# A change to a kernel

A Trainium2 kernel in raw Bass. Each change is traced through the code before it is run; then its result is given, and at the end why.

## The inputs

From the reference program:

~~~python
D_MODEL = 1024
BATCH = 1
SEQ = 1024
DEPTH = 1
GRID_W = 64
CTX_LEN = 256
EPS = 1e-6
CONV_CH = 256
CONV_WIDTH = 31
GDN_HEADS = 4
GDN_DK = 64
GDN_DV = 64
GDN_WIDTH = GDN_HEADS * GDN_DV
GDN_QKV = 2 * GDN_HEADS * GDN_DK + GDN_WIDTH
SHORT_CONV = 5
GDN_CHUNK = 64
HEAD_DIM = 64
ATTN_Q_HEADS = 8
ATTN_KV_HEADS = 2
ATTN_GROUP = ATTN_Q_HEADS // ATTN_KV_HEADS
ATTN_WIDTH = ATTN_Q_HEADS * HEAD_DIM
Q_BLOCK = 128
ROPE_THETA = 10000.0
MIX_WIDTH = CONV_CH + GDN_WIDTH + ATTN_WIDTH
N_GROUPS = 4
EXPERTS_PER_GROUP = 8
N_EXPERTS = N_GROUPS * EXPERTS_PER_GROUP
TOP_K = 2
D_EXPERT = 512
MOE_BLOCK = 128
IN_SIZES = (GDN_QKV, 2 * GDN_HEADS, 2 * GDN_HEADS,
            ATTN_KV_HEADS * HEAD_DIM, ATTN_KV_HEADS * HEAD_DIM,
            CONV_CH, CONV_CH, GDN_WIDTH, ATTN_WIDTH)
CTX_STATE_COLS = GDN_QKV + 4 * GDN_HEADS + 2 * ATTN_KV_HEADS * HEAD_DIM
D_IN = CTX_STATE_COLS + 2 * CONV_CH + GDN_WIDTH + ATTN_WIDTH
kernel_name = "hybrid_conv_deltanet_gqa_hmoe_dit"
~~~

The reference program's inputs, by name, type and shape:

~~~text
x: float32 [1, 1024, 1024]
c: float32 [1, 1024]
ctx: float32 [1, 256, 1024]
c_ctx: float32 [1024]
mod_w: float32 [1, 1024, 6144]
mod_b: float32 [1, 6144]
norm1_g: float32 [1, 1024]
norm2_g: float32 [1, 1024]
w_in: float32 [1, 1024, 2320]
conv_dw_w: float32 [1, 31, 256]
conv_dw_b: float32 [1, 256]
conv_ln_g: float32 [1, 256]
conv_ln_b: float32 [1, 256]
conv_pw_w: float32 [1, 256, 256]
conv_pw_b: float32 [1, 256]
gdn_conv_w: float32 [1, 5, 768]
gdn_a_log: float32 [1, 2, 4]
gdn_dt_bias: float32 [1, 2, 4]
gdn_norm_g: float32 [1, 64]
attn_q_norm_g: float32 [1, 64]
attn_k_norm_g: float32 [1, 64]
w_out: float32 [1, 1024, 1024]
router_group_w: float32 [1, 1024, 4]
router_group_b: float32 [1, 4]
router_expert_w: float32 [1, 1024, 32]
router_expert_b: float32 [1, 32]
expert_w_gate: float32 [1, 32, 1024, 512]
expert_w_up: float32 [1, 32, 1024, 512]
expert_w_down: float32 [1, 32, 512, 1024]
final_norm_g: float32 [1024]
~~~

## The kernel

This version passes the check below. Parts that the changes do not touch are left out, as marked.

~~~python
from contextlib import ExitStack
import concourse.bass as bass
from concourse import mybir
F32 = mybir.dt.float32
F32R = mybir.dt.float32r
I32 = mybir.dt.int32
U32 = mybir.dt.uint32
ALU = mybir.AluOpType
ACT = mybir.ActivationFunctionType
AX = mybir.AxisListType
P = 128
D = 1024
KT = D // P
L, LC = 1024, 256
NT, NCT = L // P, LC // P
# ... lines 16 to 25 left out
def constants():
# ... lines 27 to 35 left out
    row = np.repeat(np.arange(L // 64), 64).astype(np.float32)
# ... lines 37 to 47 left out
def trunk(nc, x, c, ctx_in, c_ctx, mod_w, mod_b, norm1_g, norm2_g, w_in,
# ... lines 49 to 53 left out
    with ctx:
        live = []
        def sem(name):
            live.append(nc.alloc_semaphore(name))
            return live[-1]
# ... lines 59 to 64 left out
        arena = ctx.enter_context(nc.sbuf_tensor("arena", [P, CUT], F32))
        small = ctx.enter_context(nc.sbuf_tensor("small", [P, ALL - CUT], F32))
        psum = ctx.enter_context(nc.psum_tensor("psum", [P, 8, 512], F32))
        def at(kb, *dims, dt=F32):
            n = 1
            for d in dims:
                n *= d
            o = int(kb * 256)
            v = arena[:, o:o + n] if o < CUT else small[:, o - CUT:o - CUT + n]
            if dt != F32:
                v = v.bitcast(dt)
            if len(dims) == 2:
                v = v.rearrange("p (a b) -> p a b", a=dims[0])
            elif len(dims) == 3:
                v = v.rearrange("p (a b c) -> p a b c", a=dims[0], b=dims[1])
            elif len(dims) == 4:
                v = v.rearrange("p (a b c d) -> p a b c d", a=dims[0], b=dims[1], c=dims[2])
            return v
# ... lines 83 to 108 left out
        ident = at(199.75, P)
# ... lines 110 to 114 left out
        ssq, rstd = at(o + .375, 16), at(o + .4375, 16)
        epst = at(o + .5, 1)
# ... lines 117 to 126 left out
        NX = 19 + NE + 5
        xn_dram = nc.dram_tensor("normed_rows", (L, D), F32).ap()
        y_dram = nc.dram_tensor("expert_out", (NX * P, D), F32).ap()
        gate_dram = nc.dram_tensor("gate_rows", (2, D), F32).ap()
        s_small, s_id = sem("s_small"), sem("s_id")
        s_x = [sem(f"s_x{i}") for i in range(TA)]
        s_w12, s_w12b, s_wkv, s_w3, s_modb = sem("s_w12"), sem("s_w12b"), sem("s_wkv"), sem("s_w3"), sem("s_modb")
        s_ring = [sem(f"s_ring{i}") for i in range(3)]
        s_pads, s_cs = sem("s_pads"), sem("s_cs")
        s_slice, s_modrow, s_cols, s_colv = sem("s_slice"), sem("s_modrow"), sem("s_cols"), sem("s_colv")
        s_gates = sem("s_gates")
        s_ssq, s_std, s_rstd, s_xn = sem("s_ssq"), sem("s_std"), sem("s_rstd"), sem("s_xn")
        s_pj, s_pja, s_pjd = sem("s_pj"), sem("s_pja"), sem("s_pjd")
        s_tap, s_tapt, s_tapv, s_col, s_gain, s_rope = (sem("s_" + n) for n in ("tap", "tapt", "tapv", "col", "gain", "rope"))
        s_pad2, s_sc, s_silu, s_conv = (sem("s_" + n) for n in ("pad2", "sc", "silu", "conv"))
        s_kv, s_ssk, s_stdk, s_kn = (sem("s_" + n) for n in ("kv", "ssk", "stdk", "kn"))
        s_sqp, s_ssq2, s_std2, s_rec, s_vq, s_pq = (sem("s_" + n) for n in ("sqp", "ssq2", "std2", "rec", "vq", "pq"))
        s_ones, s_mean, s_xc, s_sqc, s_var, s_lstd, s_lrec, s_ln, s_hc = (
            sem("s_" + n) for n in ("ones", "mean", "xc", "sqc", "var", "lstd", "lrec", "ln", "hc"))
# ... lines 146 to 159 left out
        s2_kt, s2_ktv, s2_ktl, s2_zo, s2_zk, s2_zero, s2_idr = (
            sem("s2_" + n) for n in ("kt", "ktv", "ktl", "zo", "zk", "zero", "idr"))
        s2_t, s2_qt, s2_a, s2_nm, s2_row, s2_rowv = (sem("s2_" + n) for n in ("t", "qt", "a", "nm", "row", "rowv"))
        s2_hi, s2_qs, s2_hi2, s2_qs2 = sem("s2_hi"), sem("s2_qs"), sem("s2_hi2"), sem("s2_qs2")
        s2_zrow, s2_fill, s2_pw = sem("s2_zrow"), sem("s2_fill"), sem("s2_pw")
        s2_st, s2_exp, s2_pv, s2_first, s2_add, s2_den, s2_rec, s2_o = (
            sem("s2_" + n) for n in ("st", "exp", "pv", "first", "add", "den", "rec", "o"))
        s2_part = sem("s2_part")
        s2_pwm, s2_out, s2_ev = sem("s2_pwm"), sem("s2_out"), sem("s2_ev")
# ... lines 169 to 200 left out
        def evac_jobs(eng, me, n0, n1):
            for n in range(n0, n1):
# ... lines 203 to 210 left out
                if kind == "xT":
                    a0, na = GROUPS[i]
                    w = 1 if i == 0 else 0
                    dst, src = hT[:, j, a0 * P:(a0 + na) * P], b[:, 0:na * P]
                    if e == "A":
                        nc.scalar.activation(dst, src, ACT.Identity, bias=colB1[:, j, w:w + 1],
                                             scale=colA1[:, j, w:w + 1]).then_inc(done, 1)
# ... lines 218 to 231 left out
                if kind == "qkv":
                    t0, nt = CHUNKS[j]
                    o = 2 + t0 + (4 if j else 0)
                    dst, src = qkvT[:, i, o:o + nt], b[:, 0:nt]
                elif kind == "kv":
                    nc.scalar.activation(ab[:, i, :], b[:, 0:16], ACT.Copy)
                    dst, src = kvtok[:, i, :], b[:, 16:272]
# ... lines 239 to 241 left out
                elif kind == "q":
# ... lines 243 to 245 left out
                    dst, src = qtok[:, i, :], b
                if e == "A":
                    nc.scalar.activation(dst, src, ACT.Copy).then_inc(done, 1)
                else:
                    nc.vector.tensor_copy(dst, src).then_inc(done, 1)
# ... lines 251 to 286 left out
        def split_queries(eng, e, n, hi, split, before_):
            hh, h = divmod(n, QH)
            src, dst = qn[:, hh * 4:hh * 4 + 4, h, :], q_hl[n % 4]
            if n >= 4:
                eng.wait_ge(s2_row, n - 3)
            e.tensor_copy(dst[:, :, 0:64], src).then_inc(hi, 1)
            eng.wait_ge(hi, before_ + 1)
            e.tensor_tensor(dst[:, :, 64:128], src, dst[:, :, 0:64], ALU.subtract).then_inc(split, 1)
# ... lines 295 to 345 left out
        def _(sp):
            sp.dma_start(ident, cst[:, 0:P]).then_inc(s_id, 16)
# ... lines 348 to 395 left out
        def _(pool):
            nc.gpsimd.memset(eps_h[:, 0:1], EPS)
            nc.gpsimd.memset(eps_h[:, 1:2], 64 * EPS)
            nc.gpsimd.memset(epst, EPS).then_inc(s_pads, 1)
# ... lines 400 to 437 left out
        def _(act):
# ... lines 439 to 441 left out
            for a in range(TA):
# ... lines 443 to 445 left out
                nc.scalar.activation(at(194.75, D), xin[:, a, :], ACT.Square,
                                     accum_out=ssq[:, a:a + 1]).then_inc(s_ssq, 1)
                if a in (1, 5, 9):
# ... lines 449 to 451 left out
                    nc.scalar.activation(rstd[:, a0:a0 + na], ssq[:, a0:a0 + na], ACT.Sqrt, bias=epst,
                                         scale=1.0 / D).then_inc(s_std, 1)
# ... lines 454 to 467 left out
            nc.scalar.activation(idr, ident, ACT.Copy).then_inc(s2_idr, 1)
            act.wait_ge(s_ssk, 1)
            nc.scalar.activation(ssh[:, 64:84], ssh[:, 64:84], ACT.Sqrt, bias=eps_h[:, 0:1], scale=1.0 / HD).then_inc(s_stdk, 1)
# ... lines 471 to 476 left out
            for t in range(NT):
# ... lines 478 to 480 left out
                nc.scalar.activation(v, v, ACT.Sqrt, bias=eps_h[:, 1:2], scale=1.0).then_inc(s_std2, 1)
                if t == 0:
                    for hh in range(2):
                        act.wait_ge(s_var, hh + 1)
                        nc.scalar.activation(lstd[hh], psum[:, 2 * hh, :], ACT.Sqrt, bias=eps_h[:, 0:1]).then_inc(s_lstd, 1)
# ... lines 486 to 488 left out
            for m in range(2):
                nc.scalar.activation(cacc[:, m], cacc[:, m], ACT.Silu,
                                     bias=ccol[:, 2, m:m + 1], scale=ccol[:, 1, m:m + 1]).then_inc(s_hc, 1)
# ... lines 492 to 501 left out
        def _(dve):
# ... lines 503 to 528 left out
            for g, (a0, na) in enumerate(GROUPS):
                dve.wait_ge(s_std, g + 1)
                nc.vector.reciprocal(rstd[:, a0:a0 + na], rstd[:, a0:a0 + na]).then_inc(s_rstd, 1)
                dve.wait_ge(s_rstd, g + 1)
                for a in range(a0, a0 + na):
                    nc.vector.tensor_scalar(xin[:, a, :], xin[:, a, :], rstd[:, a:a + 1], None, ALU.mult).then_inc(s_xn, 1)
# ... lines 535 to 588 left out
            def layer_norm(hh):
                dve.wait_ge(s_lstd, hh + 1)
                nc.vector.reciprocal(lstd[hh], lstd[hh]).then_inc(s_lrec, 1)
# ... lines 592 to 623 left out
            for t in range(NT):
# ... lines 625 to 632 left out
                nc.vector.reciprocal(rsh[:, 8 * t:8 * t + 8], ssh[:, 8 * t:8 * t + 8]).then_inc(s_rec, 1)
# ... lines 634 to 654 left out
        def _(pe):
# ... lines 656 to 663 left out
            def mod_columns(g):
# ... lines 665 to 669 left out
                for h in {0: (0, 1), 1: (1,), 2: (0,)}[g]:
                    for k in range(KT):
                        o = (h * KT + k) * 2
                        row = modrow[0:2, h * D:(h + 1) * D]
                        cols = row[:, k * P:(k + 1) * P] if g == 0 else row[:, k::KT]
# ... lines 675 to 782 left out
        def _(sp):
            sp.dma_start(wpw, conv_pw_w.rearrange("a (k p) n -> p (a k) n", p=P)).then_inc(s2_pw, 16)
            sp.wait_ge(s2_zrow, 1)
            sp.dma_start(y_dram.rearrange("(p b) (a n) -> p (b a) n", p=P, n=256),
                         zrow.unsqueeze(1).broadcast_to([P, NX * D // 256, 256])).then_inc(s2_fill, 16)
            sp.wait_ge(s2_pw, 16)
            sp.wait_ge(s2_fill, 16)
        @b2.gpsimd
        def _(pool):
            nc.gpsimd.memset(zrow, 0.0).then_inc(s2_zrow, 1)
            for p in range(PAIRS):
                for j in range(3, KTL):
                    for b in range(2):
                        k = 2 * (KTL - 3) * p + 2 * (j - 3) + b
                        pool.wait_ge(s2_exp, order2(p, j, b) + 1)
                        if j == 3:
                            pool.wait_ge(s2_first, 2 * p + b + 1)
                        else:
                            pool.wait_ge(s2_add, k - 1)
                        nc.gpsimd.tensor_tensor(acc[:, p % 2, b], acc[:, p % 2, b], pT[:, order2(p, j, b) % 8], ALU.add
                                                ).then_inc(s2_add, 1)
                    if p + 2 < PAIRS and j in (4, 6):
                        n = heads_of(p + 2)[j == 6]
                        split_queries(pool, nc.gpsimd, n, s2_hi2, s2_qs2, n - SPLIT_DVE)
        @b2.vector
        def _(dve):
# ... lines 809 to 818 left out
            def inverse(p, half_):
# ... lines 820 to 824 left out
                nc.vector.reciprocal(inv[:, c_], psum[:, MISC, c_]).then_inc(s2_rec, 1)
# ... lines 826 to 848 left out
        def _(act):
# ... lines 850 to 864 left out
            for p in range(PAIRS):
                more = p + 1 < PAIRS
                for jj in range(KTL // 2):
# ... lines 868 to 880 left out
                    if p < 4 and jj == 4:
                        m, hh = p % 2, p // 2
                        act.wait_ge(s2_pwm, p + 1)
                        nc.scalar.activation(convT[:, m, hh * 512:(hh + 1) * 512], psum[:, MISC, :], ACT.Identity,
                                             bias=ccol[:, 3, m:m + 1]).then_inc(s2_out, 1)
# ... lines 886 to 1018 left out
        def sems(names):
            return (sem("s3_" + n) for n in names.split())
        s3_cst, s3_row, s3_one, s3_clear = sems("cst row one clear")
# ... lines 1022 to 1027 left out
        s3_low = [sem("s3_low0"), sem("s3_low1")]
        s3_sys, s3_base, s3_back, s3_inv = ([sem(f"s3_{n}{g}") for g in range(2)] for n in ("sys", "base", "back", "inv"))
# ... lines 1030 to 1038 left out
        def half(c_):
# ... lines 1040 to 1158 left out
        def _(act):
# ... lines 1160 to 1177 left out
            nc.scalar.activation(gy, gy, ACT.Ln, bias=1.0).then_inc(s3_abs, 1)
# ... lines 1179 to 1183 left out
            nc.scalar.activation(v[:, :, 1], v[:, :, 1], ACT.Sqrt, bias=e2[:, 0:1], scale=1.0).then_inc(s3_stdn, 1)
# ... lines 1185 to 1194 left out
            def decayed(t):
# ... lines 1196 to 1198 left out
                nc.scalar.activation(decay[:, t % 2], decay[:, t % 2], ACT.Exp, scale=-1.0).then_inc(s3_D, 1)
# ... lines 1200 to 1213 left out
            def merged(t, level):
                act.wait_ge(s3_WT, 2 * t + 1 + level)
                for c_ in range(2):
                    last = nc.scalar.activation(WT_[half(c_), t % 2], bank(4 * (t % 2) + c_)[half(c_)], ACT.Copy)
                last.then_inc(s3_WTv, 1)
            def corner(t):
                act.wait_ge(s3_R32, t + 1)
                for c_ in range(2):
                    r = slice(64 * c_ + 32, 64 * c_ + 64)
                    last = nc.scalar.activation(X_all[r, t, 4:8, 0:32], bank(4 * (t % 2) + 2 + c_)[r, 4:8, 0:32], ACT.Copy)
                last.then_inc(s3_T1, 1)
            def outputs(t):
# ... lines 1226 to 1229 left out
                for c_ in range(2):
                    last = nc.scalar.activation(wT_all[:, t, :, half(c_)], bank(b0 + c_)[:, 0:4], ACT.Copy)
# ... lines 1232 to 1246 left out
        def _(dve):
# ... lines 1248 to 1331 left out
            chain(nc.vector.reciprocal(ssn, ssn))
# ... lines 1333 to 1351 left out
            def inverse(t):
                b0 = 4 * (t % 2)
                dve.wait_ge(s3_RT, t + 1)
                for c_ in range(2):
                    r = half(c_)
# ... lines 1357 to 1359 left out
                for c_ in range(2):
                    r = half(c_)
                    last = nc.vector.tensor_tensor(X_all[r, t], X_all[r, t], bank(b0 + 2 + c_)[r], ALU.add)
                last.then_inc(s3_X, 1)
            def corner(t):
                dve.wait_ge(s3_R32, t + 1)
                for c_ in range(2):
                    r = slice(64 * c_, 64 * c_ + 32)
                    last = nc.vector.tensor_copy(XT_all[r, t, 0:4, 32:64], bank(4 * (t % 2) + 2 + c_)[r, 0:4, 32:64])
                last.then_inc(s3_T0, 1)
            def outputs(t):
                dve.wait_ge(s3_u, t + 1)
                for c_ in range(2):
                    r = half(c_)
# ... lines 1374 to 1382 left out
        def _(pe):
            for t in range(TA):
# ... lines 1385 to 1388 left out
                for m in range(4):
                    last = nc.tensor.transpose(psum[:, 2 * t % 4, m * P:(m + 1) * P], qkvT[:, m, o:o + P], ident)
                last.then_inc(s3_tr, 1)
                for m in range(2):
                    last = nc.tensor.transpose(psum[:, (2 * t + 1) % 4, m * P:(m + 1) * P], qkvT[:, 4 + m, o:o + P], ident)
# ... lines 1394 to 1401 left out
            for c_ in range(2):
                r = half(c_)
                for d in range(2):
                    last = nc.tensor.matmul(psum[half(d), 5 + 2 * c_, 256:256 + TA * NH].rearrange("p (t h) -> p t h", h=NH),
                                            onesf[r, 0:64], gx[r, :, d], start=True, stop=True)
            last.then_inc(s3_pre, 1)
            def transposed(t):
# ... lines 1409 to 1414 left out
                for a in range(2 if lat(t) else 1):
                    for m in range(2):
                        v = tok[:, t, 1 - a].rearrange("p h d -> p (h d)")[:, m * P:(m + 1) * P]
                        i = 2 * a + m
                        nc.tensor.transpose(psum[:, 0, i * P:(i + 1) * P], v, ident)
                pe.wait_ge(s3_kb, t + 1)
                for i in range(4):
                    last = nc.tensor.transpose(psum[:, 1, i * P:(i + 1) * P],
                                               kb[:, 2 * i:2 * i + 2].rearrange("p h n -> p (h n)"), ident)
# ... lines 1424 to 1430 left out
            def gram(t):
# ... lines 1432 to 1435 left out
                for d in range(2):
                    for hh in range(2):
                        for c_ in range(2):
                            for hp in range(2):
                                k_, b_ = kT[half(hp), hh, half(c_)], bT[half(hp), 2 * d + hh, half(c_)]
                                lhs, rhs = (b_, k_) if d == 0 else (k_, b_)
                                n = 2 * d + hh
                                last = nc.tensor.matmul(psum[half(c_), 2 + hp, n * HD:(n + 1) * HD], lhs, rhs,
# ... lines 1444 to 1452 left out
                for hh in range(2):
                    for c_ in range(2):
                        for hp in range(2):
                            last = nc.tensor.matmul(psum[half(c_), 4 + hp, hh * HD:(hh + 1) * HD],
                                                    kT[half(hp), hh, half(c_)], kT[half(hp), 2 + hh, half(c_)],
# ... lines 1458 to 1466 left out
            def blocks(b, t, lhs, rhs, which=range(8)):
                for a in which:
                    for c_ in range(2):
                        r = half(c_)
# ... lines 1471 to 1504 left out
            def outputs(t):
# ... lines 1506 to 1511 left out
                for d in range(2):
                    for h in range(NH):
                        for c_ in range(2):
                            r = half(c_)
                            last = nc.tensor.matmul(psum[half(d), b0 + c_, h * HD:(h + 1) * HD], kvb[r, d, h, 0:64],
                                                    inverse_t(d, h, r), start=True, stop=True)
                last.then_inc(s3_w, 1)
                if lat(t):
                    pe.wait_ge(s3_qg, t + 1 - NCT)
                    for h in range(NH):
                        o = 256 + h % 2 * P
                        last = nc.tensor.transpose(psum[:, b0 + h // 2, o:o + P], qg[:, h].rearrange("p d n -> p (d n)"), ident)
                    last.then_inc(s3_qgt, 1)
                for d in range(2):
                    for h in range(NH):
                        for c_ in range(2):
                            r = half(c_)
# ... lines 1529 to 1542 left out
        third.close()
# ... lines 1544 to 1547 left out
        x1 = at(65, NT, D)
# ... lines 1549 to 1554 left out
        fourth = ExitStack()
        b4 = fourth.enter_context(nc.Block())
        def sems4(names):
            return (sem("s4_" + n) for n in names.split())
# ... lines 1559 to 1561 left out
        s4_v, s4_oss, s4_std, s4_y, s4_yt, s4_yv, s4_mm, s4_ev, s4_res = sems4("v oss std y yt yv mm ev res")
        s4_ssq, s4_rms, s4_rrms, s4_xn = sems4("ssq rms rrms xn")
        @b4.sync
        def _(sp):
            for k in range(KT):
                sp.dma_start(wo[k], w_out[0, k * P:(k + 1) * P, :]).then_inc(s4_wo, 16)
            sp.wait_ge(s4_o, 2 * 16)
            sp.wait_ge(s4_S, 2 * STEPS)
            sp.dma_start(gate1, drow(gate_dram[0:1, :])).then_inc(s4_g1, 16)
            sp.dma_start(xr, x.rearrange("a (t p) n -> p (a t) n", p=P)).then_inc(s4_x, 16)
        @b4.gpsimd
        def _(pool):
            nc.gpsimd.memset(S_, 0.0).then_inc(s4_zero, 1)
            for i in range(STEPS):
                for d in range(2):
                    t, c_ = chunk_of(i, d)
                    r = slice(64 * c_, 64 * c_ + 64)
                    rd = slice(64 * d, 64 * d + 64)
                    n = 2 * i + d
                    if n:
                        pool.wait_ge(s4_kd, n)
                    if i >= 2:
                        pool.wait_ge(s4_up, 2 * (i - 2) + d + 1)
                        if d == 0:
                            pool.wait_ge(s4_up, 2 * (i - 2) + 2)
                    nc.gpsimd.tensor_tensor(kd[r, i % 2], tok[r, t, 1], heads(ekd[r, t, d]), ALU.mult).then_inc(s4_kd, 1)
                if i:
                    pool.wait_ge(s4_S, 2 * i)
                else:
                    pool.wait_ge(s4_zero, 1)
                pool.wait_ge(s4_kd, 2 * i + 2)
                for d in range(2):
                    t, c_ = chunk_of(i, d)
                    rd = slice(64 * d, 64 * d + 64)
                    if d:
                        pool.wait_ge(s4_Sg, 2 * i + 1)
                    nc.gpsimd.tensor_tensor(Sg[rd], S_[rd, i % 2], heads(glb[rd, c_, t]), ALU.mult).then_inc(s4_Sg, 1)
        @b4.scalar
        def _(act):
            for i in range(4, STEPS):
                for d in range(2):
                    t, c_ = chunk_of(i, d)
                    r = slice(64 * c_, 64 * c_ + 64)
                    n = 2 * (i - 4) + d
                    act.wait_ge(s4_o1, n + 1)
                    if n >= 4:
                        act.wait_ge(s4_o, n - 2 if d == 0 else n - 3)
                    nc.scalar.activation(o1s[r, i % 2].rearrange("p h n -> p (h n)"), psum[r, 4 + d, 0:256], ACT.Copy
                                         ).then_inc(s4_o1c, 1)
            act.wait_ge(s4_oss, 1)
            nc.scalar.activation(oss, oss, ACT.Sqrt, bias=epst, scale=1.0 / HD).then_inc(s4_std, 1)
            for n in range(4):
                m, hh = divmod(n, 2)
                act.wait_ge(s4_yt, n + 1)
                nc.scalar.activation(gdnT[:, m, hh * 512:(hh + 1) * 512], psum[:, n, :], ACT.Copy).then_inc(s4_yv, 1)
            for t in range(NT):
                act.wait_ge(s4_res, 2 * t + 2)
                if t:
                    act.wait_ge(s4_ssq, t)
                nc.scalar.activation(psum[:, 0:2, :].rearrange("p a n -> p (a n)"), x1[:, t], ACT.Square,
                                     accum_out=ssq[:, t:t + 1]).then_inc(s4_ssq, 1)
                act.wait_ge(s4_ssq, t + 1)
                nc.scalar.activation(rstd[:, t:t + 1], ssq[:, t:t + 1], ACT.Sqrt, bias=epst, scale=1.0 / D
                                     ).then_inc(s4_rms, 1)
        @b4.vector
        def _(dve):
# ... lines 1628 to 1631 left out
            for i in range(STEPS):
                for d in range(2):
                    t, c_ = chunk_of(i, d)
                    r = slice(64 * c_, 64 * c_ + 64)
# ... lines 1636 to 1643 left out
                for d in range(2):
                    t, c_ = chunk_of(i, d)
                    rd = slice(64 * d, 64 * d + 64)
# ... lines 1647 to 1655 left out
                if i >= 4:
                    for d in range(2):
                        t, c_ = chunk_of(i, d)
                        r = slice(64 * c_, 64 * c_ + 64)
# ... lines 1660 to 1670 left out
            chain(nc.vector.reciprocal(oss, oss))
# ... lines 1672 to 1677 left out
            def normalise(t):
                dve.wait_ge(s4_rms, t + 1)
                nc.vector.reciprocal(rstd[:, t:t + 1], rstd[:, t:t + 1]).then_inc(s4_rrms, 1)
# ... lines 1681 to 1683 left out
                nc.vector.tensor_scalar(xn[t], x1[:, t], rstd[:, t:t + 1], None, ALU.mult).then_inc(s4_xn, 1)
            for n in range(2 * NT):
                t, hh = divmod(n, 2)
                cols = slice(hh * 512, (hh + 1) * 512)
                dve.wait_ge(s4_mm, n + 1)
                nc.vector.tensor_tensor(x1[:, t, cols], psum[:, 4 + n % 4, :], gate1[:, cols], ALU.mult).then_inc(s4_ev, 1)
                dve.wait_ge(s4_ev, n + 1)
                nc.vector.tensor_tensor(x1[:, t, cols], x1[:, t, cols], xr[:, t, cols], ALU.add).then_inc(s4_res, 1)
# ... lines 1692 to 1695 left out
        def _(pe):
            pe.wait_ge(s4_zero, 1)
            for i in range(STEPS):
                for d in range(2):
                    t, c_ = chunk_of(i, d)
                    r, rd = slice(64 * c_, 64 * c_ + 64), slice(64 * d, 64 * d + 64)
# ... lines 1702 to 1708 left out
                if i >= 4:
                    for d in range(2):
                        t, c_ = chunk_of(i, d)
                        r, rd = slice(64 * c_, 64 * c_ + 64), slice(64 * d, 64 * d + 64)
# ... lines 1713 to 1718 left out
                for d in range(2):
                    t, c_ = chunk_of(i, d)
                    r, rd = slice(64 * c_, 64 * c_ + 64), slice(64 * d, 64 * d + 64)
# ... lines 1722 to 1729 left out
                if i >= 4:
                    for d in range(2):
                        t, c_ = chunk_of(i, d)
                        r = slice(64 * c_, 64 * c_ + 64)
# ... lines 1734 to 1753 left out
            for n in range(4):
                m, hh = divmod(n, 2)
                for t in range(4):
                    last = nc.tensor.transpose(psum[:, n, t * P:(t + 1) * P],
                                               otok[:, hh * 4 + t, 2 * m:2 * m + 2].rearrange("p h n -> p (h n)"), ident)
# ... lines 1759 to 1765 left out
        fourth.close()
# ... lines 1767 to 1781 left out
        NS = len(STEPS6)
        SHARED = {s for s in range(1, NS) if STEPS6[s] == STEPS6[s - 1]}
# ... lines 1784 to 1805 left out
        before = at(172, NT + 1, NE)
# ... lines 1807 to 1821 left out
        slot1, slot2 = at(202.75, NT, dt=I32), at(202.875, NT, dt=I32)
        exs, loop_e, loop_n = at(203, NE, dt=I32), at(203.25, NE + 1, dt=I32), at(203.5, 1, dt=I32)
        spill_e = at(203.53125, SPILL, dt=I32)
        NB = NX
        table, loop_rows, loop_mark = at(193, NB, dt=I32), at(193.5, 1, dt=I32), at(193.75, NE + 3)
# ... lines 1827 to 1834 left out
        fifth = ExitStack()
        b5 = fifth.enter_context(nc.Block())
        def sems5(names):
            return (sem("s5_" + n) for n in names.split())
# ... lines 1839 to 1841 left out
        s5_sel, s5_rank, s5_slot, s5_ord = sems5("sel rank slot ord")
# ... lines 1843 to 1848 left out
        s6_w = [sem(f"s6_w{i}") for i in range(NR)]
        s6_G, s6_U, s6_D = sem("s6_G"), sem("s6_U"), sem("s6_D")
        s6_xg, s6_col = sem("s6_xg"), sem("s6_col")
# ... lines 1852 to 1854 left out
        done6 = {"G": s6_G, "U": s6_U, "D": s6_D}
        from6 = {"G": gw, "U": uw, "D": dw}
        order6 = []
        for s in range(NS):
# ... lines 1859 to 1861 left out
        place6 = {k: (i % NR, i // NR + 1, order6[i - NR] if i >= NR else None) for i, k in enumerate(order6)}
        def last_use(s):
            return s + 1 if s + 1 in SHARED else s
        LOOP_SLOT = {"G": place6["G", NS - 1, 0], "U": place6["U", NS - 1, 0], "D": place6["D", NS - 2, 0]}
        LOOP_SLOT = {kind: (slot, max(n for s_, n, _ in place6.values() if s_ == slot))
                     for kind, (slot, _, _) in LOOP_SLOT.items()}
        LAST_SLOT = len(order6) % NR, len(order6) // NR + 1, order6[-NR]
        assert LAST_SLOT[0] not in [slot for slot, _ in LOOP_SLOT.values()]
        def expert_in(sp, kind, s, h):
            slot, n, before_ = place6[kind, s, h]
# ... lines 1872 to 1878 left out
            sp.dma_start(ring6[slot], from6[kind][:, bass.ds(ex, 1)].rearrange("p e f -> p (e f)")).then_inc(s6_w[slot], 16)
        EARLY6 = 5
        @b5.sync
        def _(sp):
            sp.dma_start(wr[:, :, 0:NG], router_group_w.rearrange("a (p k) n -> p (a k) n", p=P)).then_inc(s5_wr, 16)
            sp.dma_start(wr[:, :, NG:], router_expert_w.rearrange("a (p k) n -> p (a k) n", p=P)).then_inc(s5_wr, 16)
            sp.dma_start(rbias[:, 0:NG], drow(router_group_b)).then_inc(s5_wr, 16)
            sp.dma_start(rbias[:, NG:], drow(router_expert_b)).then_inc(s5_wr, 16)
            sp.dma_start(early, cst[:, M_EARLY * P:(M_EARLY + 1) * P]).then_inc(s5_early, 16)
            for t in range(NT):
                sp.dma_start(xn_dram[t * P:(t + 1) * P, :], xn[t]).then_inc(s5_xn, 16)
            sp.wait_ge(s5_ex, 1)
            sp.wait_ge(s5_l, 1)
            for kind, s, h in order6[:EARLY6]:
                expert_in(sp, kind, s, h)
        @b5.gpsimd
        def _(pool):
            e = nc.gpsimd
            e.memset(zer, 0.0)
            e.memset(ones5, 1.0)
            e.memset(loop_zero, 0)
            e.memset(gpad, NEG)
            f = dict(allow_small_or_imprecise_dtypes=True)
            e.iota(e_row, [[1, NE]], base=0, channel_multiplier=0, **f)
            e.iota(g_row, [[1, NG], [0, EPG]], base=0, channel_multiplier=0, **f)
            e.iota(j_row, [[P, 8]], base=0, channel_multiplier=0, **f)
            e.iota(b_row, [[1, NE]], base=0, channel_multiplier=0, **f)
            e.iota(rev_row, [[-1, NE]], base=NE - 1, channel_multiplier=0, **f)
            e.iota(rev_col, [[0, 1]], base=NE - 1, channel_multiplier=-1, **f)
            e.iota(blk_edge, [[P, NB + 1]], base=0, channel_multiplier=0, **f)
            e.iota(lane_row, [[1, P]], base=0, channel_multiplier=0, **f)
            e.iota(tok_col, [[P, NT]], base=0, channel_multiplier=1, **f)
            e.iota(e_col, [[0, 1]], base=0, channel_multiplier=1, **f).then_inc(s5_iota, 1)
            e.iota(loop_y, [[1, NE + 1]], base=LOOP_ROW // P + SPILL - 1, channel_multiplier=0, **f).then_inc(s5_iota, 1)
            pool.wait_ge(s5_iota, 2)
            e.iota(loop_y[:, 0:1], [[0, 1]], base=first_row(NS - 1) // P, channel_multiplier=0, **f).then_inc(s5_iota, 1)
        @b5.scalar
        def _(act):
            for n in range(2 * KT):
                hh, k = divmod(n, KT)
                if k % 2 == 0:
                    act.wait_ge(s5_t, n + 1)
                    nc.scalar.activation(h2T[:, hh, k], psum[:, n % 4, :], ACT.Identity, bias=colB2[:, k:k + 1],
                                         scale=colA2[:, k:k + 1]).then_inc(s5_ta, 1)
            for hh in range(2):
                act.wait_ge(s5_lt, hh + 1)
                nc.scalar.activation(lgT[0:NG + NE, hh], psum[0:NG + NE, 4 + hh, :], ACT.Copy).then_inc(s5_ltc, 1)
            act.wait_ge(s5_le, 1)
            nc.scalar.activation(gexp, gexp, ACT.Exp).then_inc(s5_exp, 1)
            act.wait_ge(s5_le, 2)
            nc.scalar.activation(e2, e2, ACT.Exp).then_inc(s5_e2, 1)
            act.wait_ge(s5_tab, 1)
            nc.scalar.activation(table, psum[:, 4, 0:NB], ACT.Copy).then_inc(s5_table, 1)
            nc.scalar.activation(wtab, psum[:, 4, NB:2 * NB], ACT.Copy)
            nc.scalar.activation(loop_w[:, 1:], psum[:, 4, 2 * NB - NL:2 * NB], ACT.Copy)
            b = NB + first_row(NS - 1) // P
            nc.scalar.activation(loop_w[:, 0:1], psum[:, 4, b:b + 1], ACT.Copy).then_inc(s5_table, 1)
        @b5.vector
        def _(dve):
# ... lines 1938 to 1993 left out
            chain(e.reciprocal(w1, wsum))
# ... lines 1995 to 2028 left out
            def wide(row):
                return row.unsqueeze(1).broadcast_to([P, NT, NE])
# ... lines 2031 to 2035 left out
            for sel, sf, slot in ((sel1, slf1, slot1), (sel2, slf2, slot2)):
                chain(e.tensor_tensor(sel, sel, pos, ALU.mult))
                chain(e.tensor_reduce(sf, sel, AX.X, ALU.add))
                e.tensor_copy(slot, sf).then_inc(s5_slot, 1)
            dve.wait_ge(s5_xn, 16 * NT)
            for n, (sf, w) in enumerate(((slf1, w1), (slf2, w2))):
# ... lines 2042 to 2059 left out
            r = STEPS6[NS - 1][0][3]
# ... lines 2061 to 2063 left out
        def _(pe):
            for n in range(2 * KT):
# ... lines 2066 to 2071 left out
                for t in range(4):
                    last = nc.tensor.transpose(psum[:, n % 4, t * P:(t + 1) * P],
                                               xn[4 * hh + t][:, k::KT], ident)
# ... lines 2075 to 2084 left out
            for t in range(NT):
                pe.wait_ge(s5_ltc, t // 4 + 1)
                last = nc.tensor.matmul(psum[:, 6, t * ne:(t + 1) * ne],
                                        lgT[0:ne, t // 4, (t % 4) * P:(t % 4 + 1) * P], ident[0:ne, 0:ne],
# ... lines 2089 to 2108 left out
        fifth.close()
        xg = at(177, D)
        xT = at(181, KT, P)
        hid, hT = at(185, FE), at(189, FT, P)
        ye = at(194.5, D)
        gate2 = at(187, 512), at(191, 512)
        sixth = ExitStack()
        b6 = sixth.enter_context(nc.Block())
# ... lines 2117 to 2122 stand in the diff
            if isinstance(b, int):
                return rows[b * P:(b + 1) * P, :]
            return rows.rearrange("(b p) n -> b p n", p=P)[bass.ds(b, 1)].rearrange("b p n -> (b p) n")
        def rows_of(s):
            return first_row(s) // P if isinstance(s, int) and s < NS else s + (LOOP_ROW // P + SPILL - NS)
        @b6.sync
        def _(sp):
            sp.wait_ge(s5_loop, 1)
            for s in range(NS):
                for kind, u in (("G", s), ("U", s), ("D", s - 1)):
                    if u >= 0 and u not in SHARED:
                        for h in range(WIDTH[u]):
                            if order6.index((kind, u, h)) >= EARLY6:
                                expert_in(sp, kind, u, h)
            n = trips(sp)
            def loop_in(kind, i, at_):
                slot = LOOP_SLOT[kind][0]
                ex = sp.value_load(loop_e[0:1, bass.ds(at_, 1)], min_val=0, max_val=NE - 1)
                sp.wait_ge(done6[kind], i + (NS if kind != "D" else NS - 1))
                sp.dma_start(ring6[slot], from6[kind][:, bass.ds(ex, 1)].rearrange("p e f -> p (e f)")
                             ).then_inc(s6_w[slot], 16)
            with sp.Fori(0, n) as i:
                loop_in("G", i, i + 1)
                loop_in("U", i, i + 1)
                loop_in("D", i, i)
            ex = sp.value_load(loop_e[0:1, bass.ds(n, 1)], min_val=0, max_val=NE - 1)
# ... lines 2149 to 2154 stand in the diff
                b = rows_of(s)
                if isinstance(b, int):
                    which = table[:, b:b + 1]
                else:
                    which = loop_rows
                    col = table[:, bass.ds(b, 1)]
                    nc.gpsimd.tensor_tensor(loop_rows, col, loop_zero, ALU.add).then_inc(s6_col, 1)
                    pool.wait_ge(s6_col, s - NS)
                    nc.gpsimd.tensor_tensor(loop_mark[:, bass.ds(s - NS, 1)], epst, epst, ALU.add)
                nc.gpsimd.indirect_dma_start(xg, None, xn_dram[:, :], bass.IndirectOffsetOnAxis(ap=which, axis=0)
                                             ).then_inc(s6_xg, 16)
            pool.wait_ge(s5_table, 1)
            pool.wait_ge(s5_xn, 16 * NT)
            rows_in(0)
            for s in range(1, NS + 1):
                pool.wait_ge(s6_X, s)
                rows_in(s)
            n = trips(pool)
            with pool.Fori(0, n) as i:
# ... lines 2174 to 2180 stand in the diff
                act.wait_ge(s6_X, s + 1)
                for k in range(4):
                    last = nc.scalar.activation(xT[:, k], psum[:, 2, k * P:(k + 1) * P], ACT.Identity,
                                                bias=colB2[:, k:k + 1], scale=colA2[:, k:k + 1])
                last.then_inc(s6_xA, 1)
            def gate(s):
                act.wait_ge(s6_G, s + 1)
                nc.scalar.activation(hid, psum[:, 0, :], ACT.Silu).then_inc(s6_sg, 1)
            def hidden(s):
                act.wait_ge(s6_H, s + 1)
                nc.scalar.activation(hT, psum[:, 6, :].rearrange("p (k n) -> p k n", k=FT), ACT.Copy).then_inc(s6_hT, 1)
            def result(s):
                act.wait_ge(s6_yD, s + 1)
                if isinstance(s, int):
                    b = first_row(s) // P
                else:
                    b = act.value_load(loop_y[0:1, bass.ds(s - (NS - 1), 1)], min_val=0, max_val=NX - 1)
                act.dma_start(row_block(y_dram, b), ye).then_inc(s6_yst, 16)
            def step(s):
                gate(s)
                tokens(s + 1)
                if not isinstance(s, int) or s:
                    result(s - 1)
                hidden(s)
            for hh in range(2):
                act.dma_start(gate2[hh], drow(gate_dram[1:2, 512 * hh:512 * hh + 512])).then_inc(s6_g2, 16)
            tokens(0)
            for s in range(NS):
                step(s)
            n = trips(act)
# ... lines 2211 to 2216 stand in the diff
            dve.wait_ge(s6_g2, 32)
            def tokens(s):
                dve.wait_ge(s6_X, s + 1)
                for k in range(4, 8):
                    last = nc.vector.tensor_scalar(xT[:, k], psum[:, 3, (k - 4) * P:(k - 3) * P],
                                                   colA2[:, k:k + 1], colB2[:, k:k + 1], ALU.mult, ALU.add)
                last.then_inc(s6_xD, 1)
            def hidden(s):
# ... lines 2225 to 2227 left out
            def result(s, stored):
                dve.wait_ge(s6_D, s + 1)
# ... lines 2230 to 2233 left out
                else:
                    w = loop_w[:, bass.ds(s - (NS - 1), 1)]
# ... lines 2236 to 2240 left out
                hidden(s)
                tokens(s + 1)
                if not isinstance(s, int) or s:
                    result(s - 1, None if isinstance(s, int) and s == 1 else (s - 1) * 16)
            tokens(0)
            for s in range(NS):
                step(s)
            n = trips(dve)
# ... lines 2249 to 2254 stand in the diff
                pe.wait_ge(s6_xg, (s + 1) * 16)
                for k in range(KT):
                    last = nc.tensor.transpose(psum[:, 2 + k // 4, (k % 4) * P:(k % 4 + 1) * P], xg[:, k::KT], ident)
                last.then_inc(s6_X, 1)
            def product(bank, lhs, ws, n, cols):
                for k in range(n):
                    for first, width, w in ws:
                        m = 32 if width == 96 else width
                        for c in range(first, first + width, m):
                            last = nc.tensor.matmul(psum[c:c + m, bank, :], lhs[:, k, c:c + m],
                                                    w.rearrange("p (k f) -> p k f", k=n)[:, k, cols],
                                                    start=k == 0, stop=k == n - 1)
                return last
            def landed(kind, s):
                ws = []
                if isinstance(s, int) and s < NS:
                    for h, (first, width, _, _) in enumerate(STEPS6[s]):
                        slot, n, _ = place6[kind, owner(s), h]
                        pe.wait_ge(s6_w[slot], 16 * n)
                        ws.append((first, width, ring6[slot]))
                else:
                    slot, n = LOOP_SLOT[kind]
                    pe.wait_ge(s6_w[slot], (s + (n + 1 - (NS if kind != "D" else NS - 1))) * 16)
                    ws.append((0, P, ring6[slot]))
                return ws
            def gate(s):
# ... lines 2281 to 2284 left out
                product(0, xT, landed("G", s), KT, slice(0, FE)).then_inc(s6_G, 1)
            def up(s):
                if not isinstance(s, int) or s:
                    pe.wait_ge(s6_h, s)
                product(1, xT, landed("U", s), KT, slice(0, FE)).then_inc(s6_U, 1)
            def down(s, ws=None):
# ... lines 2291 to 2294 left out
                for hh in range(2):
                    last = product(4 + hh, hT, ws, FT, slice(512 * hh, 512 * hh + 512))
                last.then_inc(s6_D, 1)
            def hidden(s):
# ... lines 2299 to 2301 left out
                for k in range(FT):
                    last = nc.tensor.transpose(psum[:, 6, k * P:(k + 1) * P], hid[:, k::FT], ident)
# ... lines 2304 to 2308 left out
                if before_ is not None:
                    down(before_)
                hidden(s)
            tokens(0)
            for s in range(NS):
                step(s, s - 1 if s else None)
            n = trips(pe)
            with pe.Fori(0, n) as i:
                step(i + NS, i + (NS - 1))
# ... lines 2318 to 2372 stand in the diff
        "router_group_w", "router_group_b", "router_expert_w", "router_expert_b",
        "expert_w_gate", "expert_w_up", "expert_w_down", "final_norm_g"]
def kernel(**inputs):
    import numpy as np
    import concourse.bacc as bacc
    from concourse.bass_utils import run_bass_kernel_spmd
    nc = bacc.Bacc("TRN2", target_bir_lowering=False, num_devices=1)
    arrays, args = {}, []
# ... lines 2381 to 2389 left out
~~~

## The check

Each version is built for the chip and then run in the instruction-level simulator with its race detector on. The run must end, and the outputs must be finite and agree with the reference within bounds. A version can fail by a data race, a semaphore race, a deadlock, NaN or inf, wrong values, a read of memory that it has not written, or a refusal by the build. The simulator fills memory that was never written with NaN and refuses most reads of bytes that still belong to an earlier tile.

## Change 1, to the kernel above

~~~diff
--- before.py
+++ after.py
@@ -2117,6 +2117,15 @@
         def sems6(names):
             return (sem("s6_" + n) for n in names.split())
         s6_X, s6_xA, s6_xD, s6_sg, s6_h, s6_H, s6_hT, s6_yD, s6_yst, s6_g2 = sems6("X xA xD sg h H hT yD yst g2")
+        y1, y2 = at(0, NT, D), at(32, NT, D)
+        gainF = at(101, D)
+        sq7 = at(113, D)
+        yo = at(117, NT, D)
+        s7_y = [sem(f"s7_y{t}") for t in range(NT)]
+        s7_row, s7_sum, s7_pe, s7_x2, s7_ssq, s7_std, s7_rstd, s7_out, s7_st = (
+            sem("s7_" + n) for n in "row sum pe x2 ssq std rstd out st".split())
+        PE_SUMS = (1, 3, 5, 6)
+        SUM_BANK = {t: 6 * (i % 2) for i, t in enumerate(PE_SUMS)}
         def trips(eng):
             return eng.value_load(loop_n[0:1, 0:1], min_val=1, max_val=NE)
         def row_block(rows, b):
@@ -2149,6 +2158,12 @@
             slot, _, before_ = LAST_SLOT
             sp.wait_ge(done6[before_[0]], last_use(before_[1]) + 1)
             sp.dma_start(ring6[slot], dw[:, bass.ds(ex, 1)].rearrange("p e f -> p (e f)")).then_inc(s6_w[slot], 16)
+            sp.wait_ge(s6_D, n + NS)
+            sp.dma_start(gainF, final_norm_g.partition_broadcast(P)).then_inc(s7_row, 16)
+            for t in range(NT):
+                sp.wait_ge(s7_out, t + 1)
+                sp.dma_start(out[0, t * P:(t + 1) * P, :], yo[:, t]).then_inc(s7_st, 16)
+            sp.wait_ge(s7_st, 16 * NT)
         @b6.gpsimd
         def _(pool):
             def rows_in(s):
@@ -2174,7 +2189,13 @@
                 pool.wait_ge(s6_X, i + (NS + 1))
                 rows_in(i + (NS + 1))
             pool.wait_ge(s6_xg, (n + (NS + 1)) * 16)
+            nc.gpsimd.tensor_tensor(loop_mark[:, 0:1], epst, epst, ALU.add)
             pool.wait_ge(s6_yst, (n + NS) * 16)
+            nc.gpsimd.tensor_tensor(loop_mark[:, 1:2], epst, epst, ALU.add)
+            for t in range(NT):
+                for dst, slot in ((y1, slot1), (y2, slot2)):
+                    nc.gpsimd.indirect_dma_start(dst[:, t], None, y_dram[:, :],
+                                                 bass.IndirectOffsetOnAxis(ap=slot[:, t:t + 1], axis=0)).then_inc(s7_y[t], 16)
         @b6.scalar
         def _(act):
             def tokens(s):
@@ -2211,6 +2232,13 @@
             with act.Fori(0, n) as i:
                 step(i + NS)
             result(n + (NS - 1))
+            for t in range(NT):
+                act.wait_ge(s7_x2, t + 1)
+                if t:
+                    act.wait_ge(s7_ssq, t)
+                nc.scalar.activation(sq7, x1[:, t], ACT.Square, accum_out=ssq[:, t:t + 1]).then_inc(s7_ssq, 1)
+                act.wait_ge(s7_ssq, t + 1)
+                nc.scalar.activation(rstd[:, t:t + 1], ssq[:, t:t + 1], ACT.Sqrt, bias=epst, scale=1.0 / D).then_inc(s7_std, 1)
         @b6.vector
         def _(dve):
             dve.wait_ge(s5_table, 2)
@@ -2249,6 +2277,30 @@
             with dve.Fori(0, n) as i:
                 step(i + NS)
             result(n + (NS - 1), (n + (NS - 1)) * 16)
+            def rows_added(t):
+                if t in SUM_BANK:
+                    dve.wait_ge(s7_pe, PE_SUMS.index(t) + 1)
+                    for hh in range(2):
+                        half = x1[:, t, 512 * hh:512 * hh + 512]
+                        last = nc.vector.tensor_tensor(half, half, psum[:, SUM_BANK[t] + hh, :], ALU.add)
+                else:
+                    dve.wait_ge(s7_y[t], 32)
+                    nc.vector.tensor_tensor(x1[:, t], x1[:, t], y1[:, t], ALU.add).then_inc(s7_sum, 1)
+                    dve.wait_ge(s7_sum, len([u for u in range(t + 1) if u not in SUM_BANK]))
+                    last = nc.vector.tensor_tensor(x1[:, t], x1[:, t], y2[:, t], ALU.add)
+                last.then_inc(s7_x2, 1)
+            for t in range(NT + 1):
+                if t < NT:
+                    rows_added(t)
+                if t:
+                    u = t - 1
+                    if u == 0:
+                        dve.wait_ge(s7_row, 16)
+                    dve.wait_ge(s7_std, u + 1)
+                    nc.vector.reciprocal(rstd[:, u:u + 1], rstd[:, u:u + 1]).then_inc(s7_rstd, 1)
+                    dve.wait_ge(s7_rstd, u + 1)
+                    nc.vector.scalar_tensor_tensor(yo[:, u], x1[:, u], rstd[:, u:u + 1], gainF, ALU.mult, ALU.mult
+                                                   ).then_inc(s7_out, 1)
         @b6.tensor
         def _(pe):
             def tokens(s):
@@ -2318,55 +2370,16 @@
             slot, count, _ = LAST_SLOT
             pe.wait_ge(s6_w[slot], 16 * count)
             down(n + (NS - 1), [(0, P, ring6[slot])])
+            for i, t in enumerate(PE_SUMS):
+                pe.wait_ge(s7_y[t], 32)
+                if i >= 2:
+                    pe.wait_ge(s7_x2, PE_SUMS[i - 2] + 1)
+                for hh in range(2):
+                    cols = slice(512 * hh, 512 * hh + 512)
+                    nc.tensor.matmul(psum[:, SUM_BANK[t] + hh, :], ident, y1[:, t, cols], start=True, stop=False)
+                    last = nc.tensor.matmul(psum[:, SUM_BANK[t] + hh, :], ident, y2[:, t, cols], start=False, stop=True)
+                last.then_inc(s7_pe, 1)
         sixth.close()
-        y1, y2 = at(0, NT, D), at(32, NT, D)
-        gainF = at(101, D)
-        sq7 = at(113, D)
-        yo = at(117, NT, D)
-        seventh = ExitStack()
-        b7 = seventh.enter_context(nc.Block())
-        s7_y = [sem(f"s7_y{t}") for t in range(NT)]
-        s7_row, s7_sum, s7_x2, s7_ssq, s7_std, s7_rstd, s7_out, s7_st = (
-            sem("s7_" + n) for n in "row sum x2 ssq std rstd out st".split())
-        @b7.gpsimd
-        def _(pool):
-            for t in range(NT):
-                for dst, slot in ((y1, slot1), (y2, slot2)):
-                    nc.gpsimd.indirect_dma_start(dst[:, t], None, y_dram[:, :],
-                                                 bass.IndirectOffsetOnAxis(ap=slot[:, t:t + 1], axis=0)).then_inc(s7_y[t], 16)
-        @b7.sync
-        def _(sp):
-            sp.dma_start(gainF, final_norm_g.partition_broadcast(P)).then_inc(s7_row, 16)
-            for t in range(NT):
-                sp.wait_ge(s7_out, t + 1)
-                sp.dma_start(out[0, t * P:(t + 1) * P, :], yo[:, t]).then_inc(s7_st, 16)
-            sp.wait_ge(s7_st, 16 * NT)
-        @b7.scalar
-        def _(act):
-            for t in range(NT):
-                act.wait_ge(s7_x2, t + 1)
-                if t:
-                    act.wait_ge(s7_ssq, t)
-                nc.scalar.activation(sq7, x1[:, t], ACT.Square, accum_out=ssq[:, t:t + 1]).then_inc(s7_ssq, 1)
-                act.wait_ge(s7_ssq, t + 1)
-                nc.scalar.activation(rstd[:, t:t + 1], ssq[:, t:t + 1], ACT.Sqrt, bias=epst, scale=1.0 / D).then_inc(s7_std, 1)
-        @b7.vector
-        def _(dve):
-            dve.wait_ge(s7_row, 16)
-            for t in range(NT + 1):
-                if t < NT:
-                    dve.wait_ge(s7_y[t], 32)
-                    nc.vector.tensor_tensor(x1[:, t], x1[:, t], y1[:, t], ALU.add).then_inc(s7_sum, 1)
-                    dve.wait_ge(s7_sum, t + 1)
-                    nc.vector.tensor_tensor(x1[:, t], x1[:, t], y2[:, t], ALU.add).then_inc(s7_x2, 1)
-                if t:
-                    u = t - 1
-                    dve.wait_ge(s7_std, u + 1)
-                    nc.vector.reciprocal(rstd[:, u:u + 1], rstd[:, u:u + 1]).then_inc(s7_rstd, 1)
-                    dve.wait_ge(s7_rstd, u + 1)
-                    nc.vector.scalar_tensor_tensor(yo[:, u], x1[:, u], rstd[:, u:u + 1], gainF, ALU.mult, ALU.mult
-                                                   ).then_inc(s7_out, 1)
-        seventh.close()
 _INS = ["x", "c", "ctx", "c_ctx", "mod_w", "mod_b", "norm1_g", "norm2_g", "w_in",
         "conv_dw_w", "conv_dw_b", "conv_ln_g", "conv_ln_b", "conv_pw_w", "conv_pw_b",
         "gdn_conv_w", "gdn_a_log", "gdn_dt_bias", "gdn_norm_g", "attn_q_norm_g", "attn_k_norm_g", "w_out",
~~~

### Trace

1. The hunks in order.
 - Hunk 1: declares `y1` (0 to 32 KiB), `y2` (32 to 64), `gainF` (101 to 105), `sq7` (113 to 117), `yo` (117 to 149), the `s7_*` semaphores with a new `s7_pe`, `PE_SUMS` and `SUM_BANK` inside the sixth block.
 - Hunk 2 (sync): waits on `s6_D`, loads `gainF`, stores `yo`.
 - Hunk 3 (gpsimd): writes `loop_mark` columns 0 and 1, then issues sixteen gathers from `y_dram`.
 - Hunk 4 (scalar): squares and roots of `x1`.
 - Hunk 5 (vector): row sums, reciprocal, output. Four of the eight tiles now take their sum from PSUM.
 - Hunk 6 (tensor): identity matmuls into banks 0, 1, 6, 7. The seventh block is removed, and the boundary between the blocks with it.

2. Names and counts. The string "row sum pe x2 ssq std rstd out st" has nine words for nine targets. `SUM_BANK` evaluates to {1: 0, 3: 6, 5: 0, 6: 6}. The local `half` in `rows_added` hides the function `half` only inside `rows_added`, which does not call it. One semaphore more than before is allocated.

3. Sync. Does `sp.wait_ge(s6_D, n + NS)` cover every down product? `down` runs for steps 0 to n+NS-1, with one increment each, so the total is n+NS and the last is met only at the end. The ring locations are left out. If `gainF` lies over a ring slot, its earlier readers are PE products, finished by then. Earlier ring loads were each awaited by PE: `landed` waits `s6_w`, and the last load is awaited by `pe.wait_ge(s6_w[slot], 16 * count)`. The load into `gainF` therefore follows both.

4. Loop loads, by hand for n = 1. `loop_in("G", 0, 1)`, U likewise, and `loop_in("D", 0, 0)` are issued. Step NS consumes G and U, and `down(NS-1)` consumes D. The extra load into `LAST_SLOT` goes to `down(NS)`. No ring load is left in flight under `y1`, `y2` or `yo`.

5. Gathers. Could they read `y_dram` before the last store, now that no block boundary stands between? Scalar's `result` runs for s = 0 to n+NS-1, giving (n+NS)*16 on `s6_yst`. Pool waits for exactly `(n + NS) * 16`, the total, so no partial fill can meet it. The Trainium skill's DMA page says that the full increment means the data has landed. The zero fill was awaited in an earlier block. The DRAM read is ordered.

6. Do the gathers overwrite ring bytes that PE still reads? The last store follows `s6_yD`, the vector result follows `dve.wait_ge(s6_D, s + 1)`, and that follows the last product. The chain PE, vector, scalar DMA, Pool covers all ring reads. `yo` and `sq7` are written later still, behind `s7_y[0]`.

7. The marks. `rows_in(i + (NS+1))` writes column i+1 in the loop, so the first trip writes column 1 and trip n column n, at most 32 of 35. The new lines write columns 0 and 1. Column 0 is fresh. Column 1 was written by the same engine on trip 0. Is that second write unordered? Both are Pool instructions with identical operands over the same partitions. The GPSIMD page of the Trainium skill says that each core starts instruction N+1 after finishing its share of N, and warns only about partitions that another core wrote. Here each core rewrites its own partitions. For n ≥ 2 there is also `pool.wait_ge(s6_col, s - NS)`, reaching 2 on a Pool instruction queued after the first mark. For n = 1 the waits between are on `s6_xg` and `s6_yst`, behind a DMA issued after that mark. The bytes are never read in the printed lines. The passing code does use a separate column per trip and guards an overlapping iota with `s5_iota`, so a strict detector leaves some doubt for n = 1.

8. Scalar tail. At t = 0 it waits `s7_x2` ≥ 1, writes `sq7` and `ssq`, waits `s7_ssq` ≥ 1, and writes `rstd`. At t = 1 the wait on `s7_ssq` ≥ 1 orders the second write of `sq7`. At t = 7 the waits are 8 and 7. `x1[:, t]` is final when `s7_x2` reaches t+1, because vector increments once per tile in order.

9. PE banks. Trip i = 0 is t = 1 in banks 0 and 1; earlier readers there are scalar's Silu and the vector product. PE waits `s7_y[1]` ≥ 32, which comes after Pool saw all stores. The vector result that scalar's last store needs comes after the vector `hidden`, which waits for the last Silu on `s6_sg`. Trip i = 1 is t = 3 in banks 6 and 7; the copy of bank 6 into `hT` also precedes scalar's last store. Trip i = 2, t = 5, waits `s7_x2` ≥ 2, meaning tile 1 has been added. Trip i = 3, t = 6, waits ≥ 4, meaning tile 3 has been added. No bank is rewritten under a reader, and vector reads only after the matching `s7_pe` value 1 to 4.

10. Accumulation. Each half has `start=True, stop=False`, then `start=False, stop=True`, in its own 2 KiB bank of 512 fp32. The PSUM page says that the first clears its bank's bits and the second adds where they are set. The two halves use different banks. The value is y1 + y2 through `ident`, and vector adds `x1`. The association differs by rounding only. The vector add has one PSUM input, which is legal.

11. Vector counts. `s7_sum` is incremented for t = 0, 2, 4, 7, and the lengths waited for are 1, 2, 3, 4. For the PSUM tiles, `last` is the second half, with the first ahead of it in the strict FIFO. The wait on `s7_row` now comes before the first use of `gainF`. `reciprocal` waits `s7_std` ≥ u+1, and the output waits `s7_rstd` ≥ u+1.

12. Cycle search. PE trip 2 needs `s7_x2` = 2, which needs `s7_pe` = 1 from trip 0. Vector at t = 5 needs `s7_pe` = 3 and has given `s7_x2` = 5 already. Trip 3 needs 4. Scalar needs only `s7_x2` and itself; sync needs `s6_D`, then `s7_out`. Nothing closes a cycle.

13. Weighing. The riskiest data access is the gather into former ring space and from `y_dram`, closed by `pool.wait_ge(s6_yst, (n + NS) * 16)`. The remaining doubt is the rewritten column 1 of `loop_mark`, a same-engine rewrite of identical bytes that each core carries out in order. The forecast is a pass.

Verdict before the run: it passes the check (chance of passing: 70 in 100).

### Result

The version failed with a data race.

~~~text
RaceCondition: Single-core race (core 0)
WRITE(arena) without proper synchronization with prior op WRITE(arena) which is Pool instruction #393, but this WRITE is only synchronized with Pool instructions through #392.
Prior Instruction I-11435 :  PL TensorTensor out=[dt.float32@arena_set:R[Pool_tmp_11440][[49788, 128], [1, 1]]] in=[dt.float32@small_set+1604:[[3212, 128], [1, 1]], dt.float32@small_set+1604:[[3212, 128], [1, 1]]] op=AluOpType.add 
Current Instruction I-11458 :  PL TensorTensor wait:S[s6_yst]>=R[Pool_tmp_11455] out=[dt.float32@arena_set+49601:[[49788, 128], [1, 1]]] in=[dt.float32@small_set+1604:[[3212, 128], [1, 1]], dt.float32@small_set+1604:[[3212, 128], [1, 1]]] op=AluOpType.add 
~~~

## Why change 1 failed

Another version passed the same check. Against the failing version:

~~~diff
--- before.py
+++ after.py
@@ -2121,6 +2121,7 @@
         gainF = at(101, D)
         sq7 = at(113, D)
         yo = at(117, NT, D)
+        rows_mark, stores_mark = at(194, 1), at(194.125, 1)
         s7_y = [sem(f"s7_y{t}") for t in range(NT)]
         s7_row, s7_sum, s7_pe, s7_x2, s7_ssq, s7_std, s7_rstd, s7_out, s7_st = (
             sem("s7_" + n) for n in "row sum pe x2 ssq std rstd out st".split())
@@ -2189,9 +2190,9 @@
                 pool.wait_ge(s6_X, i + (NS + 1))
                 rows_in(i + (NS + 1))
             pool.wait_ge(s6_xg, (n + (NS + 1)) * 16)
-            nc.gpsimd.tensor_tensor(loop_mark[:, 0:1], epst, epst, ALU.add)
+            nc.gpsimd.tensor_tensor(rows_mark, epst, epst, ALU.add)
             pool.wait_ge(s6_yst, (n + NS) * 16)
-            nc.gpsimd.tensor_tensor(loop_mark[:, 1:2], epst, epst, ALU.add)
+            nc.gpsimd.tensor_tensor(stores_mark, epst, epst, ALU.add)
             for t in range(NT):
                 for dst, slot in ((y1, slot1), (y2, slot2)):
                     nc.gpsimd.indirect_dma_start(dst[:, t], None, y_dram[:, :],
~~~

The message names the pair. `loop_mark` is `at(193.75, NE + 3)`, so it starts at element 193.75 × 256 = 49600, and `arena_set+49601` is column 1: the added `nc.gpsimd.tensor_tensor(loop_mark[:, 1:2], epst, epst, ALU.add)`. The prior write, #393, has a register offset. It is the mark in `rows_in`, `loop_mark[:, bass.ds(s - NS, 1)]`, and with s = i + (NS + 1) the first trip writes column 1.

That mark increments no semaphore. The last Pool completion waited on is the `s6_col` increment of the instruction before it, likely #392. `s6_xg` and `s6_yst` count DMA completions and say nothing about #393. The earlier write to column 0 raised nothing, so addresses appear to be resolved and the loop likely ran once; from two trips, the next `s6_col` wait covers the first mark.

The deciding rule comes from the message: Pool program order does not order two Pool writes.

Hunks 1 and 2 move the marks to elements 49664 and 49696, past `loop_mark`'s 49600 to 49634. This adds no wait but truly removes the overlap. On a chip (not run) no harm follows: both writes store the same `epst + epst`, from the same start partition and thus the same cores, and no printed line reads it.

The trace in hindsight. Step 7 reached the exact pair, column 1 at n = 1, and step 13 then kept it as the remaining doubt but forecast a pass over it, calling it "a same-engine rewrite of identical bytes that each core carries out in order". That argument concerns the chip; the check is a race detector. The forecast of a pass needed the detector to grant order to successive Pool instructions, and nothing cited shows that it does.

The printed code argued otherwise: the loop's marks each use their own column, and `pool.wait_ge(s5_iota, 2)` guards a one-column rewrite of `loop_y` by the same engine. The step noted both and demoted them to "some doubt". It also set beside the pair the waits on `s6_xg` and `s6_yst`, "behind a DMA issued after that mark"; issue of a DMA after the mark does not show that the mark completed, so neither wait closes it.

The trace's counts hold on recount: columns 1 to 32 of 35, `s7_sum` 1 to 4, and the `s7_x2` thresholds 2 and 4.

To carry over. When a change adds a Pool write to a scratch buffer that a dynamic loop also writes, compute the columns for the smallest trip count and look for a wait on the completion of the earlier writer or of a later compute instruction of that engine, or an explicit drain; the semaphore of a DMA whose issuer had not waited for the earlier write, and identical bytes, do not satisfy this race detector.
